# A change to a kernel

A Trainium2 kernel in raw Bass for eight cores. Each change is traced through the code before it is run; then its result is given, and at the end why.

## The inputs

From the reference program:

~~~python
D_MODEL = 1024
BATCH = 8
SEQ = 8192
DEPTH = 1
EPS = 1e-6
D_FF = 2816
A_WIDTH = 1024
A_GROUPS = 8
A_GROUP_DIM = A_WIDTH // A_GROUPS
A_CHUNK = 128
B_HEADS = 4
B_KEY_DIM = D_MODEL // 2
B_VAL_DIM = D_MODEL
B_HEAD_K = B_KEY_DIM // B_HEADS
B_HEAD_V = B_VAL_DIM // B_HEADS
B_GATE_RANK = 16
B_GATE_TAU = 16.0
B_CHUNK = 64
IN_SIZES = (A_WIDTH, A_WIDTH,
            B_KEY_DIM, B_KEY_DIM,
            B_VAL_DIM, B_VAL_DIM,
            B_GATE_RANK,
            2 * D_MODEL)
D_IN = sum(IN_SIZES)
kernel_name = "hybrid_gmlp_gla_macaron_block"
def setup_inputs(seed: int = 0) -> dict:
    key = jax.random.key(seed)
    ks = iter(jax.random.split(key, 32))
    L = DEPTH
    def w(shape, fan_in):
        return jax.random.normal(next(ks), shape, jnp.float32) * fan_in ** -0.5
    def gain(shape):
        return 1.0 + 0.1 * jax.random.normal(next(ks), shape, jnp.float32)
    def small(shape, scale):
        return scale * jax.random.normal(next(ks), shape, jnp.float32)
    return {
        "x": jax.random.normal(next(ks), (BATCH, SEQ, D_MODEL), jnp.float32),
        "ffn1_norm": gain((L, D_MODEL)),
        "ffn1_w_in": w((L, D_MODEL, 2 * D_FF), D_MODEL),
        "ffn1_w_out": w((L, D_FF, D_MODEL), D_FF),
        "mix_norm": gain((L, D_MODEL)),
        "w_in": w((L, D_MODEL, D_IN), D_MODEL),
        "b_gate": small((L, 2 * D_MODEL), 0.1),
        "a_ln_gain": gain((L, A_WIDTH)),
        "a_ln_bias": small((L, A_WIDTH), 0.02),
        "a_w_s": w((L, A_GROUPS, A_CHUNK, A_CHUNK), A_CHUNK),
        "a_b_s": gain((L, A_GROUPS, A_CHUNK)),
        "b_w_alpha": w((L, B_GATE_RANK, B_KEY_DIM), B_GATE_RANK),
        "b_b_alpha": small((L, B_KEY_DIM), 0.5),
        "b_head_norm": gain((L, B_HEADS, B_HEAD_V)),
        "w_proj_a": w((L, A_WIDTH, D_MODEL), A_WIDTH),
        "w_proj_b": w((L, B_VAL_DIM, D_MODEL), B_VAL_DIM),
        "w_o": w((L, D_MODEL, D_MODEL), D_MODEL),
        "ffn2_norm": gain((L, D_MODEL)),
        "ffn2_w_in": w((L, D_MODEL, 2 * D_FF), D_MODEL),
        "ffn2_w_out": w((L, D_FF, D_MODEL), D_FF),
        "final_norm": gain((D_MODEL,)),
    }
~~~

## The kernel

This version passes the check below. Parts that the changes do not touch are left out, as marked.

~~~python
import numpy as np
from contextlib import ExitStack
import concourse.bass as bass
import concourse.mybir as mybir
from concourse.bass_utils import run_bass_kernel_spmd
F32 = mybir.dt.float32
BF16 = mybir.dt.bfloat16
AF = mybir.ActivationFunctionType
ALU = mybir.AluOpType
AX = mybir.AxisListType
D = 1024
DFF = 2816
# ... lines 13 to 24 left out
SHARED = {
    "v_setup": ("zero", "negh", "smask_1", "wm", "ws_part", "nba", "tabA", "t_zero", "ident", "hgh"),
    "v_norm": ("sums_read", "rs_part", "rs_moved", "rs_sum", "rs_spread", "rstd"),
    "v_first": ("in_scaled", "in_gated", "row_a_scaled", "row_a_out"),
# ... lines 29 to 75 left out
def write_program(nc, es, S, n_pass):
# ... lines 77 to 130 left out
    CN = {"F1": 0, "MX": 8, "F2": 16, "FIN": 24}
# ... lines 132 to 136 left out
    dcol = small[:, 32:48]
# ... lines 138 to 204 left out
    def tensor_program(e):
        held = [None] * 8
        turn = [0]
        def bank(mm, key, freed):
            b = turn[0] % 8
            turn[0] += 1
# ... lines 211 to 260 left out
        def row_a(m, blk):
            u = ("F1A", "f1o", m)
            W = weights(u)
            b = bank("row_a", (blk, m), ("row_a_out", blk, m))
# ... lines 265 to 278 left out
        def decay_alr(blk, hi):
            b = bank("alr_mm", (blk,), ("alr4", blk))
            e.wait_ge(*S.at("norm_h", "MX", blk, 7))
# ... lines 282 to 346 left out
        def mixer(p, hi):
            uk, uq = (p, "mw", MW["k"]), (p, "mw", MW["q"])
            W = weights(uk)
            for h in range(4):
                b = bank("k_mm", (p, h), ("k_dec", p, h))
                for kc in range(8):
                    if h == 0:
                        e.wait_ge(*S.at("norm_h", "MX", p, kc))
# ... lines 355 to 362 left out
            tok_pair(p, hi, 0, ("vb0", "vb1"), "vb_mm", "vb")
# ... lines 364 to 367 left out
            tok_pair(p, hi, 1, ("vb0", "vb1"), "vb_mm", "vb")
# ... lines 369 to 372 left out
            tok_pair(p, hi, 2, ("vb0", "vb1"), "vb_mm", "vb")
            kv(p, 1)
            scores(p, 3)
            tok_pair(p, hi, 3, ("vb0", "vb1"), "vb_mm", "vb")
            kv(p, 2)
            tok_pair(p, hi, 0, ("va0", "va1"), "va_mm", "va")
            kv(p, 3)
            for s in range(1, 4):
                tok_pair(p, hi, s, ("va0", "va1"), "va_mm", "va")
# ... lines 382 to 424 left out
        def decay(blk, hi, i):
            if i == 0:
                decay_alr(blk, hi)
            elif blk == 1:
                decay_heads(blk, (i - 1,))
            elif i == 1:
# ... lines 431 to 471 left out
        for _ in range(8):
# ... lines 473 to 498 left out
        for p in range(n_pass):
# ... lines 500 to 503 left out
            elif p == 1:
# ... lines 505 to 508 left out
            elif p < LAST:
# ... lines 510 to 536 left out
    def scalar_program(e):
        table = [None]
        turn = [0]
# ... lines 540 to 543 left out
        taken = [None] * 4
        def temp(what, key, freed):
            i = turn[0] % 4
            turn[0] += 1
            if taken[i]:
                e.wait_ge(*S.at(*taken[i]))
            taken[i] = freed
# ... lines 551 to 566 left out
        def silu_a(blk, c):
            tables("silu")
            i = S.get("tp", blk, c)
            e.wait_ge(*S.at("in_scaled", blk, c))
            e.activation(out=ta[:, i, :], in_=ta[:, i, :], func=AF.Silu).then_inc(*S.up("in_silu", blk, c))
        def decay_head(blk, h):
            t = temp("dec", (blk, h), ("scan", blk, h))
# ... lines 574 to 579 left out
        def decay_exp(blk, h):
            tables("exp")
            e.wait_ge(*S.at("scan", blk, h))
# ... lines 583 to 585 left out
        def vb(p, s, half):
            e.wait_ge(*S.at("vb_mm", p, s, half))
            e.copy(out=vbm[:, 2 * s + half, :], in_=ps[S.get("bank", "vb_mm", p, s, half)][:]).then_inc(
# ... lines 589 to 598 left out
        def va(p, s, half):
            tables("gelu")
            e.wait_ge(*S.at("va_mm", p, s, half))
            e.activation(out=Gv(s, half), in_=ps[S.get("bank", "va_mm", p, s, half)][:], func=AF.Gelu).then_inc(
# ... lines 603 to 607 left out
        def head_scale(p):
# ... lines 609 to 612 left out
            elif p:
# ... lines 614 to 616 left out
            e.wait_ge(*S.at("ss_ln", p))
            e.activation(out=rs[:], in_=rs[:], func=AF.Exp, scale=-0.5).then_inc(*S.up("ss_rs", p))
            e.wait_ge(*S.at("ss_rs", p))
            if p < 2:
                return
            e.dma_start(out=rs_d, in_=rs[0:128:32, :]).then_inc(*S.dma("rs_out", p))
        def head_copy(p, h):
            for q in range(2):
                ins = e.copy(out=rh(h)[32 * q:32 * q + 32, :], in_=rs[32 * h:32 * h + 32, :])
            ins.then_inc(*S.up("rh_s", p, h))
        def head_spread(p):
            e.wait_ge(*S.at("rs_out", p))
            e.dma_start(out=EEf[:, 2048:4096], in_=rs_d.rearrange("h n -> (h n)").partition_broadcast(128)).then_inc(
                *S.dma("rh", p))
        def r_tanh(p, t):
            tile = temp("r", (p, t), ("og", p, t))
            tables("gelu", "silu")
            e.wait_ge(*S.at("r_mm", p, t))
            e.activation(out=tile, in_=ps[S.get("bank", "r_mm", p, t)][:], func=AF.Tanh, scale=0.5).then_inc(
                *S.up("r_tanh", p, t))
        def u_gelu(p, m):
            t = temp("u", (p, m), ("u", p, m))
            tables("gelu")
            e.wait_ge(*S.at("u_mm", p, m))
            e.activation(out=t, in_=ps[S.get("bank", "u_mm", p, m)][:], func=AF.Gelu).then_inc(*S.up("u_gelu", p, m))
        def g_tanh(p, m, br):
            t = temp("g", (p, m, br), ("merged", p, m))
            tables("gelu", "silu")
            e.wait_ge(*S.at("g_mm", p, m, br))
            e.activation(out=t, in_=ps[S.get("bank", "g_mm", p, m, br)][:], func=AF.Tanh,
                         bias=bgh[:, 8 * br + m:8 * br + m + 1], scale=0.5).then_inc(*S.up("g_tanh", p, m, br))
        def silu(f, blk, c):
            t = temp("f", (f, blk, c), ("gated", f, blk, c))
            tables("silu")
            e.wait_ge(*S.at("fa_mm", f, blk, c))
            e.activation(out=t, in_=ps[S.get("bank", "fa_mm", f, blk, c)][:], func=AF.Silu).then_inc(
                *S.up("silu", f, blk, c))
        def norm_squares(kind, blk):
            for c in range(8):
                if kind == "F1":
                    ready = (f"x{buf(blk)}{c // 2}", blk)
                elif kind == "MX":
                    ready = ("row_a_out", blk, c) if blk < 3 else ("x_ffn", "F1", blk, c)
                elif kind == "F2":
                    ready = ("x_mix", blk, c)
                else:
                    ready = ("x_ffn", "F2", blk, c)
                square(kind, blk, c, ready)
                yield
        for c in range(8):
            e.wait_ge(*S.at(f"xp0{c}"))
            if c > 3:
                e.wait_ge(*S.at("sum0", c - 4))
            e.activation(out=ta[:, c % 4, :].bitcast(BF16)[:, 0:512], in_=X[0][:, c, :], func=AF.Square).then_inc(
                *S.up("sq0", c))
        tables("exp")
        e.wait_ge(*S.at("sum0", 7))
        e.activation(out=rstd[:], in_=ps[S.get("bank", "sum0")][:], func=AF.Ln, bias=eps_c, scale=1.0 / D).then_inc(
            *S.up("ln0"))
        e.wait_ge(*S.at("ln0"))
        e.activation(out=rstd[:], in_=rstd[:], func=AF.Exp, scale=-0.5).then_inc(*S.up("rstd0"))
        for c in range(3):
            square("F1A", 1, c, (f"xp1{c}",))
        silu_a(0, 0)
        silu_a(0, 1)
        for c in range(3, 8):
            square("F1A", 1, c, (f"xp1{c}",))
        silu_a(1, 0)
        silu_a(1, 1)
        for c in range(3):
            square("F1A", 2, c, (f"x2{c // 2}", 2))
        silu_a(0, 2)
        silu_a(0, 3)
        for c in range(3, 8):
            square("F1A", 2, c, (f"x2{c // 2}", 2))
        for blk, j in [(1, 1), (0, 2), (2, 0), (2, 1), (1, 2), (2, 2)] + \
                [(blk, j) for j in range(3, 11) for blk in range(3)]:
            silu_a(blk, 2 * j)
# ... lines 695 to 701 stand in the diff
            decay_exp(0, h)
# ... lines 703 to 710 stand in the diff
                e.wait_ge(*S.at("t_zero"))
            e.wait_ge(*S.at("q_dec", p, 0))
            e.copy(out=Sbf(0), in_=Tst[:].rearrange("p h n -> p (h n)")).then_inc(*S.up("sbf", p, 0, 3))
            vb(p, 0, 0)
# ... lines 715 to 730 stand in the diff
                va(p, s, 1)
            for t in range(8):
                o_square(p, t)
                r_tanh(p, t)
            head_scale(p)
            if p >= 2:
                fill = norm_squares("F1", p + 1) if not last else norm_squares("F2", p - 1)
            for m in range(8):
                if early and m < 4:
                    head_copy(p, m)
                u_gelu(p, m)
                if not early and m == 0:
                    head_spread(p)
            for m in range(8):
                g_tanh(p, m, 0)
                g_tanh(p, m, 1)
                next(fill, None)
                next(fill, None)
                if p == 0 and m >= 5:
                    decay_head(1, m - 5)
                    decay_exp(1, m - 5)
            if p == 0:
                decay_head(1, 3)
                decay_exp(1, 3)
                continue
            if p == 1:
                silu("F2", 0, 0)
                for c in range(1, NF):
                    silu("F2", 0, c)
                    if c == 1:
                        fill = norm_squares("MX", 2)
                    next(fill, None)
                    next(fill, None)
                nxt = 2
            elif not last:
                fill = norm_squares("F2", p - 1)
                for c in range(NF):
                    silu("F1", p + 1, c)
                    if c > 0:
                        next(fill, None)
                        next(fill, None)
                for _ in norm_squares("MX", p + 1):
                    pass
                for c in range(NF):
                    silu("F2", p - 1, c)
                nxt = p + 1
            else:
                fill = norm_squares("F2", p)
                silu("F2", p - 1, 0)
                for c in range(1, NF):
                    silu("F2", p - 1, c)
                    next(fill, None)
                    next(fill, None)
                for _ in norm_squares("FIN", p - 1):
                    pass
                for c in range(NF):
                    silu("F2", p, c)
                break
            fill = norm_squares("FIN", p - 1)
            next(fill)
            for h in range(4):
                decay_head(nxt, h)
                decay_exp(nxt, h)
                next(fill)
            for _ in fill:
                pass
        x = X[buf(LAST)]
        for m in range(4):
            square("END", LAST, m, ("x_ffn", "F2", LAST, m))
        for half in range(2):
            tk = slice(half * 256, half * 256 + 256)
            for m in range(4, 8):
                t = temp("end", (half, m), ("end_add", half, m))
                e.wait_ge(*S.at("x_end", half, m))
                e.activation(out=t[:, 0:256], in_=x[:, m, tk], func=AF.Square).then_inc(*S.up("end_square", half, m))
            tables("exp")
            e.wait_ge(*S.at("end_sum", half))
            e.activation(out=rstd[:, tk], in_=ps[S.get("bank", "end_sum", half)][:, 0:256], func=AF.Ln, bias=eps_c,
                         scale=1.0 / D).then_inc(*S.up("end_ln", half))
            e.wait_ge(*S.at("end_ln", half))
            e.activation(out=rstd[:, tk], in_=rstd[:, tk], func=AF.Exp, scale=-0.5).then_inc(*S.up("end_rstd", half))
    def vector_program(e):
        fill = [iter(())]
        norms = [0]
        tp = [0]
        def step(n=1):
            for _ in range(n):
                next(fill[0], None)
        def flush():
            for _ in fill[0]:
                pass
        def sq_add(kind, blk, c):
            e.wait_ge(*S.at("square", kind, blk, c))
            if c > 1:
                e.wait_ge(*S.at("sq_add", kind, blk, c - 1))
            e.tensor_tensor(out=acc[:], in0=acc[:], in1=tq[:, c % 2, :], op=ALU.add).then_inc(
                *S.up("sq_add", kind, blk, c))
        def sums_to_pool(kind, blk, t):
            n = norms[0]
            norms[0] += 1
            R = rq[:, 0:64]
            e.wait_ge(*S.at("sq_add", kind, blk, 7))
            e.transpose(out=t, in_=acc[:]).then_inc(*S.up("sums_read", n))
            e.wait_ge(*S.at("sums_read", n))
            e.tensor_reduce(out=R[:, 0:16], in_=t.rearrange("p (t n) -> p t n", t=16), axis=AX.X,
                            op=ALU.add).then_inc(*S.up("rs_part", n))
            e.wait_ge(*S.at("rs_part", n))
            for q in range(1, 4):
                ins = e.tensor_copy(out=R[0:32, 16 * q:16 * q + 16], in_=R[32 * q:32 * q + 32, 0:16])
            ins.then_inc(*S.up("rs_moved", n))
            e.wait_ge(*S.at("rs_moved", n))
            e.tensor_reduce(out=rq[0:32, 64:80], in_=R[0:32, :].rearrange("p (q t) -> p t q", q=4), axis=AX.X,
                            op=ALU.add).then_inc(*S.up("rs_sum", kind, blk))
        def scale_from_pool(kind, blk, t):
            e.wait_ge(*S.at("rs_pow", kind, blk))
            for q in range(1, 4):
                ins = e.tensor_copy(out=rq[32 * q:32 * q + 32, 64:80], in_=rq[0:32, 64:80])
            ins.then_inc(*S.up("rs_spread", kind, blk))
            e.wait_ge(*S.at("rs_spread", kind, blk))
            e.transpose(out=t.rearrange("p (t n) -> p t n", t=16),
                        in_=rq[:, 64:80].unsqueeze(2).to_broadcast([128, 16, 32])).then_inc(*S.up("rstd", kind, blk))
        def norm(kind, blk, hi=None):
            x = X[buf(blk)]
            for c in range(1, 8):
                sq_add(kind, blk, c)
                yield
            sums_to_pool(kind, blk, rstd[:])
            yield
            yield
            yield
            scale_from_pool(kind, blk, rstd[:])
            yield
            e.wait_ge(*S.at("rstd", kind, blk))
            for c in range(8):
                dst = x[:, c, :] if hi is None else H[hi][:, c, :]
                e.scalar_tensor_tensor(out=dst, in0=x[:, c, :], scalar=cols[:, CN[kind] + c:CN[kind] + c + 1],
                                       in1=rstd[:], op0=ALU.mult, op1=ALU.mult).then_inc(*S.up("norm_h", kind, blk, c))
                if hi is not None or c % 2:
                    yield
        def raw_h(blk, c, arrived):
            e.wait_ge(*S.at(*arrived))
            e.tensor_scalar(out=Hx[blk][:, c, :], in0=X[blk][:, c, :], scalar1=cols[:, c:c + 1], scalar2=None,
                            op0=ALU.mult).then_inc(*S.up("raw_h", blk, c))
        def cast_piece(j, c):
            e.wait_ge(*S.at(f"wf{c}", j))
            e.tensor_copy(out=ring[:, j, 512 * c:512 * c + 512], in_=EEf[:, 512 * c:512 * c + 512]).then_inc(
                *S.up("w_cast", j, c))
        def in_scale(blk, c):
            i = tp[0] % 4
            tp[0] += 1
            S.put(("tp", blk, c), i)
            e.wait_ge(*S.at("in_a", blk, c))
            e.tensor_tensor(out=ta[:, i, :], in0=ps[S.get("bank", "in_a", blk, c)][:], in1=rs0[blk],
                            op=ALU.mult).then_inc(*S.up("in_scaled", blk, c))
        def in_gate(blk, c):
            e.wait_ge(*S.at("in_silu", blk, c))
            e.wait_ge(*S.at("in_b", blk, c))
# ... lines 888 to 894 stand in the diff
                            op=ALU.mult).then_inc(*S.up("row_a_scaled", blk, m))
            e.wait_ge(*S.at("row_a_scaled", blk, m))
            e.scalar_tensor_tensor(out=X[blk][:, m, :], in0=ta[:, i, :], scalar=0.5, in1=X[blk][:, m, :],
                                   op0=ALU.mult, op1=ALU.add).then_inc(*S.up("row_a_out", blk, m))
        def alr_copy(blk):
            e.wait_ge(*S.at("alr_mm", blk))
            e.tensor_copy(out=alr4, in_=ps[S.get("bank", "alr_mm", blk)][:]).then_inc(*S.up("alr4", blk))
            e.wait_ge(*S.at("alr4", blk))
            e.tensor_tensor(out=alr4[0:32, :], in0=alr4[0:32, :], in1=alr4[32:64, :], op=ALU.add)
            e.tensor_tensor(out=alr4[64:96, :], in0=alr4[64:96, :], in1=alr4[96:128, :], op=ALU.add).then_inc(
                *S.up("alr2", blk))
            e.wait_ge(*S.at("alr2", blk))
            e.tensor_tensor(out=alr[0:32, :], in0=alr4[0:32, :], in1=alr4[64:96, :], op=ALU.add).then_inc(
                *S.up("alr1", blk))
            e.wait_ge(*S.at("alr1", blk))
            for h in range(1, 4):
                ins = e.tensor_copy(out=alr[32 * h:32 * h + 32, :], in_=alr[0:32, :])
            ins.then_inc(*S.up("alr", blk))
        def scan(blk, h):
            e.wait_ge(*S.at("dec_ln", blk, h))
            e.tensor_tensor_scan(out=E2(h), data0=smask[:], data1=ta[:, S.get("ta", "dec", blk, h), :], initial=0.0,
                                 op0=ALU.mult, op1=ALU.add).then_inc(*S.up("scan", blk, h))
        def chunk_decay(blk, h):
            e.wait_ge(*S.at("e1", blk, h))
            e.tensor_copy(out=dcol[:, 4 * h:4 * h + 4],
                          in_=E1(h).rearrange("p (s n) -> p s n", s=4)[:, :, 127]).then_inc(*S.up("dcol", blk, h))
        def x_row(done, mm, mmkey, dst):
            e.wait_ge(*S.at(mm, *mmkey))
            e.scalar_tensor_tensor(out=dst, in0=ps[S.get("bank", mm, *mmkey)][:], scalar=0.5, in1=dst,
                                   op0=ALU.mult, op1=ALU.add).then_inc(*S.up(*done))
        def gated(f, blk, c):
            e.wait_ge(*S.at("silu", f, blk, c))
            e.wait_ge(*S.at("fb_mm", f, blk, c))
            e.tensor_tensor(out=Bt[:, c, :], in0=ps[S.get("bank", "fb_mm", f, blk, c)][:],
                            in1=ta[:, S.get("ta", "f", f, blk, c), :], op=ALU.mult).then_inc(
                                *S.up("gated", f, blk, c))
        def score_mask(p, s):
            e.wait_ge(*S.at("sc_mm", p, s))
            e.tensor_tensor(out=scm(s).rearrange("p (h n) -> p h n", h=4),
                            in0=ps[S.get("bank", "sc_mm", p, s)][:].rearrange("p (h n) -> p h n", h=4),
                            in1=mask1[:].unsqueeze(1).to_broadcast([128, 4, 128]), op=ALU.mult).then_inc(
                                *S.up("scm", p, s))
        def state(p, s):
            for h in range(4):
                if h % 2 == 0:
                    e.wait_ge(*S.at("kv_mm", p, s, h // 2))
                e.wait_ge(*S.at("sbf", p, s, h if s else 3))
                sc = 1.0 if s == 0 else dcol[:, 4 * h + s - 1:4 * h + s]
                o = (h % 2) * 256
                e.scalar_tensor_tensor(out=Tst[:, h, :], in0=Tst[:, h, :], scalar=sc,
                                       in1=ps[S.get("bank", "kv_mm", p, s, h // 2)][:, o:o + 256],
                                       op0=ALU.mult, op1=ALU.add).then_inc(*S.up("t_new", p, s, h))
        def ln_stats(p, s):
            for half in range(2):
                e.wait_ge(*S.at("va", p, s, half))
                ins = e.bn_stats(out=bn6(s)[:, 6 * half:6 * half + 6], in_=Gv(s, half))
            ins.then_inc(*S.up("bn", p, s))
            e.wait_ge(*S.at("bn", p, s))
            e.bn_aggr(out=mv(s), in_=bn6(s)).then_inc(*S.up("mv", p, s))
        def ln_apply(p, s):
            e.wait_ge(*S.at("ln_pow", p, s))
            e.tensor_scalar(out=uT[:, :, tok(s)], in0=G2(s).rearrange("p (g n) -> p g n", g=8),
                            scalar1=mv(s)[:, 0:1], scalar2=mv(s)[:, 1:2], op0=ALU.subtract,
                            op1=ALU.mult).then_inc(*S.up("ln", p, s))
        def r_gated(p, t):
            tile = ta[:, S.get("ta", "r", p, t), :]
            e.wait_ge(*S.at("r_tanh", p, t))
            e.scalar_tensor_tensor(out=tile, in0=tile, scalar=1.0, in1=ps[S.get("bank", "r_mm", p, t)][:], op0=ALU.add,
                                   op1=ALU.mult).then_inc(*S.up("r_gated", p, t))
            e.wait_ge(*S.at("r_gated", p, t))
            e.wait_ge(*S.at("o_sq", p, t))
            e.wait_ge(*S.at("ln", p, t // 2))
            e.tensor_tensor(out=Gt(t), in0=ps[S.get("bank", "o_mm", p, t)][:], in1=tile, op=ALU.mult).then_inc(
                *S.up("og", p, t))
        def head_copies(p):
            e.wait_ge(*S.at("ss_rs", p))
            for h in range(4):
                for q in range(2, 4):
# ... lines 973 to 1007 left out
        def mix_rows(p):
            for m in range(8):
                x_row(("x_mix", p, m), "wo_mm", (p, m), X[buf(p)][:, m, :])
                step()
# ... lines 1012 to 1048 left out
        scale_from_pool("F1A", 2, rs0[2])
        e.wait_ge(*S.at("rstd", "F1A", 2))
        for blk, j in [(0, 2), (2, 0), (2, 1), (1, 2), (2, 2)] + [(blk, j) for j in range(3, 11) for blk in range(3)]:
            for c in (2 * j, 2 * j + 1):
                in_scale(blk, c)
                in_gate(blk, c)
        def constants():
            e.memset(smask[:], 1.0).then_inc(*S.up("smask_1"))
            e.wait_ge(*S.at("smask_1"))
            e.memset(smask[:].rearrange("p (s n) -> p s n", s=4)[:, :, 0:1], 0.0)
            e.wait_ge(*S.at("c_walr"))
            e.tensor_copy(out=walr[:].rearrange("p k n -> p (k n)"), in_=walr_st)
            e.wait_ge(*S.at("c_wal"))
            e.tensor_copy(out=wal4[:], in_=wal_st)
            e.wait_ge(*S.at("c_umask"))
            e.tensor_copy(out=mask1[:], in_=u_st)
            e.tensor_copy(out=ident[:, 0:1], in_=u_st[:, 0:1])
            e.tensor_tensor(out=ident[:, 1:128], in0=u_st[:, 1:128], in1=u_st[:, 0:127], op=ALU.subtract).then_inc(
                *S.up("ident"))
            e.tensor_scalar(out=hgh, in0=cols[:, CN_HG:CN_HG + 8], scalar1=0.5, scalar2=None, op0=ALU.mult).then_inc(
                *S.up("hgh"))
            e.tensor_scalar(out=bgh, in0=cols[:, CN_BG:CN_BG + 16], scalar1=0.5, scalar2=None, op0=ALU.mult)
            e.tensor_scalar(out=nba, in0=cols[:, CN_BA:CN_BA + 4], scalar1=-1.0, scalar2=None, op0=ALU.mult).then_inc(
                *S.up("nba"))
            yield
            e.wait_ge(*S.at("c_wst"))
            e.tensor_tensor(out=wm.rearrange("p (g n) -> p g n", g=8), in0=wst.rearrange("p (g n) -> p g n", g=8),
                            in1=u_st.unsqueeze(1).to_broadcast([128, 8, 128]), op=ALU.mult).then_inc(*S.up("wm", 0))
            e.wait_ge(*S.at("wm", 0))
            e.tensor_copy(out=WsTm[:].rearrange("p g n -> p (g n)"), in_=wm)
            for part in range(3):
                if part:
                    e.wait_ge(*S.at("wm", part))
                e.tensor_copy(out=ws_parts[part], in_=wm).then_inc(*S.up("ws_part", part))
                if part < 2:
                    e.wait_ge(*S.at("ws_part", part))
                    e.tensor_tensor(out=wm, in0=wm, in1=ws_parts[part], op=ALU.subtract).then_inc(
                        *S.up("wm", part + 1))
                yield
            e.wait_ge(*S.at("ws_sum"))
            e.wait_ge(*S.at("c_bs"))
            for g in range(8):
                ins = e.scalar_tensor_tensor(
                    out=tabA[:, g, :], in0=ps[S.get("bank", "ws_sum", g // 4)][:, (g % 4) * 128:(g % 4) * 128 + 128],
                    scalar=cols[:, CN_LB + g:CN_LB + g + 1], in1=tabA[:, g, :], op0=ALU.mult, op1=ALU.add)
            ins.then_inc(*S.up("tabA"))
            yield
        made = constants()
        for m in range(5):
            for blk in range(3):
                row_a(m, blk)
            next(made, None)
            if m > 0:
                sq_add("MX", 0, m)
        for m in (5, 6, 7):
            row_a(m, 0)
            sq_add("MX", 0, m)
        def rest(kind, blk, hi):
            x = X[buf(blk)]
            sums_to_pool(kind, blk, rstd[:])
            yield
            scale_from_pool(kind, blk, rstd[:])
            e.wait_ge(*S.at("rstd", kind, blk))
            yield
            for c in range(8):
                e.scalar_tensor_tensor(out=H[hi][:, c, :], in0=x[:, c, :],
                                       scalar=cols[:, CN[kind] + c:CN[kind] + c + 1], in1=rstd[:], op0=ALU.mult,
                                       op1=ALU.mult).then_inc(*S.up("norm_h", kind, blk, c))
            yield
        fill[0] = rest("MX", 0, 0)
        step()
        row_a(5, 1)
        step()
        step()
        row_a(5, 2)
        row_a(6, 1)
        row_a(6, 2)
        for _ in made:
# ... lines 1127 to 1138 stand in the diff
            if p == 0:
                fill[0] = norm("MX", 1, 1)
            elif p == 1:
                fill[0] = norm("F2", 0, 1 - hp)
            for h in range(4):
                e.wait_ge(*S.at("k_mm", p, h))
# ... lines 1145 to 1157 stand in the diff
            state(p, 0)
            score_mask(p, 2)
            step(2)
            state(p, 1)
            score_mask(p, 3)
            step(2)
            state(p, 2)
            step()
            ln_stats(p, 0)
            state(p, 3)
            ln_apply(p, 0)
            for s in range(1, 4):
                step(2)
                ln_stats(p, s)
                ln_apply(p, s)
            flush()
            for t in range(8):
                r_gated(p, t)
            for m in range(8):
                spatial(p, m)
                if early and m == 0:
                    head_copies(p)
                u_gated(p, m)
                if m > 2:
                    o_scaled(p, m - 3)
            for t in range(5, 8):
                o_scaled(p, t)
            if p >= 2:
                fill[0] = norm("F1", p + 1, 1 - hp) if not last else norm("F2", p - 1, 1 - hp)
            for m in range(8):
                branch(p, m, 0)
                step(2)
                branch(p, m, 1)
                merge(p, m)
                step(2 if m > 3 else 0)
                if p == 0 and m == 3:
                    alr_copy(1)
                if p == 0 and m >= 5:
                    scan(1, m - 5)
                    chunk_decay(1, m - 5)
            flush()
            if p == 0:
                scan(1, 3)
                chunk_decay(1, 3)
                mix_rows(0)
                hp = 1
                continue
            if p == 1:
                gated("F2", 0, 0)
                mix_rows(1)
                fill[0] = norm("MX", 2, hp)
                for c in range(1, NF):
                    gated("F2", 0, c)
                    step(2)
                flush()
                prev, nxt, hn = 0, 2, hp
            elif not last:
                gated("F1", p + 1, 0)
                mix_rows(p)
                fill[0] = norm("F2", p - 1, hp)
                for c in range(1, NF):
                    gated("F1", p + 1, c)
                    step(2)
                flush()
                fill[0] = norm("MX", p + 1, 1 - hp)
                for m in range(8):
                    x_row(("x_ffn", "F1", p + 1, m), "row_mm", ("F1", p + 1, m), X[buf(p + 1)][:, m, :])
                    if m > 0:
                        step()
                for c in range(NF):
                    gated("F2", p - 1, c)
                    step(2)
                flush()
                prev, nxt = p - 1, p + 1
                hp = 1 - hp
            else:
                gated("F2", p - 1, 0)
                mix_rows(p)
                fill[0] = norm("F2", p, hp)
                for c in range(1, NF):
                    gated("F2", p - 1, c)
                    step(2)
                flush()
                fill[0] = norm("FIN", p - 1)
                for m in range(8):
                    x_row(("x_ffn", "F2", p - 1, m), "row_mm", ("F2", p - 1, m), X[buf(p - 1)][:, m, :])
                    if m > 0:
                        step()
                for c in range(NF):
                    gated("F2", p, c)
                    step(2)
                flush()
                break
            fill[0] = norm("FIN", prev)
            for m in range(8):
# ... lines 1253 to 1255 left out
                if 2 <= m <= 5:
                    scan(nxt, m - 2)
                    chunk_decay(nxt, m - 2)
                    step()
# ... lines 1260 to 1270 left out
                if m > 4:
                    end_add(e, half, m - 1)
            end_add(e, half, 7)
        for half in range(2):
            tk = slice(half * 256, half * 256 + 256)
            e.wait_ge(*S.at("end_rstd", half))
            for c in range(8):
                e.scalar_tensor_tensor(out=x[:, c, tk], in0=x[:, c, tk], scalar=cols[:, 24 + c:25 + c],
                                       in1=rstd[:, tk], op0=ALU.mult, op1=ALU.mult).then_inc(*S.up("end_h", half, c))
    def end_add(e, half, m):
        tk = slice(half * 256, half * 256 + 256)
        t = ta[:, S.get("ta", "end", half, m), 0:256]
        e.wait_ge(*S.at("end_square", half, m))
        if half == 0 and m == 4:
            e.wait_ge(*S.at("sq_add", "END", LAST, 3))
        if m > 4:
            e.wait_ge(*S.at("end_add", half, m - 1))
        if m < 7:
            e.tensor_tensor(out=acc[:, tk], in0=acc[:, tk], in1=t, op=ALU.add).then_inc(*S.up("end_add", half, m))
        else:
            ins = e.tensor_tensor(out=tq[:, half, :].bitcast(BF16)[:, 0:256], in0=acc[:, tk], in1=t, op=ALU.add)
            ins.then_inc(*S.up("end_add", half, 7))
            S.same(("end_sq", half), ("end_add", half, 7))
    def gpsimd_program(e):
        convs = [("mw", j) for j in range(20)] + [("f2i", j) for j in range(11)] + [("f2o", j) for j in range(8)]
        made = [0]
        def convert(n, *after):
            for _ in range(n):
                if made[0] == len(convs):
                    return
                i = made[0]
                kind, j = convs[i]
                made[0] += 1
                e.wait_ge(*S.at(*after))
                if i >= 8:
                    e.wait_ge(*S.at("cv", *convs[i - 8]))
                w = w_src[kind].shape[-1]
                ins = e.dma_start(out=w_scr[kind][j][:, 0:w], in_=w_src[kind][j])
                ins.then_inc(*S.dma(f"cv{i % 8}", i))
                S.same(("cv", kind, j), (f"cv{i % 8}", i))
        def cast_load(i):
            u = units[i]
            n = w_src[u[1]].shape[-1]
            s = i % NRING
            if i >= NRING:
                e.wait_ge(*S.at("unit", *units[i - NRING]))
                e.wait_ge(*S.at("kept", *units[i - NRING]))
            e.dma_start(out=ring[:, s, 0:n], in_=w_src[u[1]][u[2]]).then_inc(*S.dma(f"wc{s}", i))
            S.same(("w_in",) + u, (f"wc{s}", i))
        def row_scale(kind, blk):
            r = rq[0:32, 64:80]
            e.wait_ge(*S.at("rs_sum", kind, blk))
            e.tensor_scalar(out=r, in0=r, scalar1=1.0 / D, scalar2=EPS, op0=ALU.mult, op1=ALU.add).then_inc(
                *S.up("rs_mean", kind, blk))
            e.wait_ge(*S.at("rs_mean", kind, blk))
            e.tensor_tensor(out=r, in0=r, in1=negh[0:32, :], op=ALU.pow).then_inc(*S.up("rs_pow", kind, blk))
        def inv_sqrt(ap, add, n, ready, done):
            e.wait_ge(*S.at(*ready))
            e.tensor_scalar(out=ap, in0=ap, scalar1=add, scalar2=None, op0=ALU.add).then_inc(*S.up("var_eps", *done))
            e.wait_ge(*S.at("var_eps", *done))
            e.tensor_tensor(out=ap, in0=ap, in1=negh[:, 0:n], op=ALU.pow).then_inc(*S.up(*done))
        e.wait_ge(*S.at("negh"))
        row_scale("F1A", 1)
        e.wait_ge(*S.at("in_b", 0, 3))
        cast_load(2)
        cast_load(3)
        row_scale("F1A", 2)
        for j in range(11):
            convert(1, "in_b", 2, 2 * j + 1)
            cast_load(j + 4)
        for m in range(5):
            if 15 + m < 19:
                e.wait_ge(*S.at("row_a", 2, m))
                cast_load(15 + m)
            convert(1, "row_a", 2, m)
        row_scale("MX", 0)
        convert(1, "row_a", 2, 5)
        convert(1, "row_a", 2, 6)
# ... lines 1349 to 1363 stand in the diff
                e.tensor_scalar(out=Tst[:, h, :], in0=Tst[:, h, :], scalar1=dcol[:, 4 * h + 3:4 * h + 4], scalar2=1.0,
                                op0=ALU.mult, op1=ALU.mult).then_inc(*S.up("t_scaled", p, h))
            for s in range(1, 4):
                inv_sqrt(mv(s)[:, 1:2], EPS, 1, ("mv", p, s), ("ln_pow", p, s))
            if early:
                convert(1, "r_mm", p, 1)
            if early:
                convert(1, "u_mm", p, 0)
                for m in (0, 3, 5):
                    convert(1, "pb_mm", p, m)
            if p == 1:
                convert(1, "fb_mm", "F2", 0, 1)
                convert(1, "fb_mm", "F2", 0, 4)
                row_scale("MX", 2)
                for c in (9, 13, 17, 20):
                    convert(1, "fb_mm", "F2", 0, c)
            elif p > 1 and not last:
                row_scale("F1", p + 1)
                row_scale("F2", p - 1)
                row_scale("MX", p + 1)
            elif last:
                row_scale("F2", p - 1)
                row_scale("F2", p)
                row_scale("FIN", p - 1)
    def sync_program(e):
        at_ = [0]
        def keep(i):
            u = units[i]
            n = w_src[u[1]].shape[-1]
            if i < 2:
                e.wait_ge(*S.at("w_cast", i, 7))
            else:
                e.wait_ge(*S.at("w_in", *u))
            e.dma_start(out=w_scr[u[1]][u[2]][:, 0:n], in_=ring[:, i % NRING, 0:n]).then_inc(
                *S.dma(f"ws{i % NRING}", i))
            S.same(("kept",) + u, (f"ws{i % NRING}", i))
        seen = set()
        def load_to(*upto):
            while at_[0] <= place[upto]:
                i = at_[0]
                at_[0] += 1
                u = units[i]
                n = w_src[u[1]].shape[-1]
                old = units[i - NRING]
                e.wait_ge(*S.at("unit", *old))
                if old[0] == "F1A":
                    e.wait_ge(*S.at("kept", *old))
                if u[1:] not in seen:
                    seen.add(u[1:])
                    if u[1] in ("f1i", "f1o"):
                        e.wait_ge(*S.at("kept", "F1A", u[1], u[2]))
                    else:
                        e.wait_ge(*S.at("cv", u[1], u[2]))
                e.dma_start(out=ring[:, i % NRING, 0:n], in_=w_scr[u[1]][u[2]][:, 0:n]).then_inc(
                    *S.dma(f"w{i % NRING}", i))
                S.same(("w_in",) + u, (f"w{i % NRING}", i))
        def load_x(blk):
            for q in range(4):
                if blk > 2:
                    e.wait_ge(*S.at(f"y{buf(blk)}{q}", blk - 3))
                e.dma_start(out=X[buf(blk)][:, 2 * q:2 * q + 2, :].rearrange("p c n -> p (c n)"),
                            in_=x_d[blk, q]).then_inc(*S.dma(f"x{buf(blk)}{q}", blk))
                S.same((f"x{buf(blk)}{q}", blk), (f"x{buf(blk)}{q}", blk))
        def store_y(blk):
            for q in range(4):
                e.wait_ge(*S.at("norm_h", "FIN", blk, 2 * q + 1))
                e.dma_start(out=y_d[blk, q], in_=X[buf(blk)][:, 2 * q:2 * q + 2, :].rearrange("p c n -> p (c n)")
                            ).then_inc(*S.dma(f"y{buf(blk)}{q}", blk))
        e.dma_start(out=cols[:], in_=cols_d).then_inc(*S.dma("c_cols"))
        for c in range(8):
            e.dma_start(out=X[0][:, c, :], in_=x_d[0, c // 2, :, (c % 2) * T:(c % 2) * T + T]).then_inc(
                *S.dma(f"xp0{c}"))
            e.dma_start(out=EEf[:, 512 * c:512 * c + 512], in_=wf_d[0, c]).then_inc(*S.dma(f"wf{c}", 0))
        for c in range(8):
            e.dma_start(out=X[1][:, c, :], in_=x_d[1, c // 2, :, (c % 2) * T:(c % 2) * T + T]).then_inc(
                *S.dma(f"xp1{c}"))
        load_x(2)
        e.dma_start(out=tabA[:].rearrange("p g n -> p (g n)"), in_=bs_d).then_inc(*S.dma("c_bs"))
# ... lines 1442 to 1489 left out
def build_nc(n_tok=SEQ):
    assert n_tok % T == 0 and n_tok // T >= 4
    known = None
    for _ in range(2):
# ... lines 1494 to 1506 left out
def make_in_maps(inputs, n_tok=SEQ, n_cores=8):
# ... lines 1508 to 1536 left out
    for name in MW_NAMES:
        if name in starts:
            mix.append(_tiles(win, starts[name] + ar(512)))
        elif name[0] == "g":
# ... lines 1541 to 1543 left out
        elif name[0] == "p":
# ... lines 1545 to 1583 left out
~~~

## The check

Each version is built for the chip and then run in the instruction-level simulator with its race detector on. The run must end, and the outputs must be finite and agree with the reference within bounds. A version can fail by a data race, a semaphore race, a deadlock, NaN or inf, wrong values, a read of memory that it has not written, or a refusal by the build. The simulator fills memory that was never written with NaN and refuses most reads of bytes that still belong to an earlier tile. The race detector takes semaphore waits and drains, with what follows from them, as order. Queue order serves between TensorE's matmuls and transposes, except in the row-tile case below; on another engine it does not order a compute instruction's write after an earlier compute instruction's read, whatever the distance. It also counts as data races, when nothing orders them, two engines on one PSUM bank and 32-partition quadrant, reads included; two matmuls from different row tiles of one tiling mode into one bank and quadrant; and two Pool instructions in which different Q7 cores both read or both write the same 16 partitions, the cores being counted from each operand's start partition. A wait on an engine's compute instruction covers its earlier compute instructions. Most reads of SBUF or PSUM bytes last written under another tensor's name are refused, padding included.

## Change 1, to the kernel above

~~~diff
--- before.py
+++ after.py
@@ -695,7 +695,8 @@
             silu_a(blk, 2 * j + 1)
         for c in range(8):
             square("MX", 0, c, ("row_a_out", 0, c))
-        taken[:] = [("row_a_out", 2, 7)] * 4
+        taken[:] = [("row_a_out", 2, 7)] * 2 + [("row_a_out", 2, 4)] * 2
+        turn[0] = 2
         for h in range(4):
             decay_head(0, h)
         for h in range(4):
@@ -703,8 +704,6 @@
         for p in range(n_pass):
             early, last = p < 2, p == LAST
             fill = norm_squares("MX", 1) if p == 0 else norm_squares("F2", 0) if p == 1 else iter(())
-            for _ in fill:
-                pass
             if p > 0:
                 e.wait_ge(*S.at("t_scaled", p - 1, 3))
             else:
@@ -715,16 +714,24 @@
             vb(p, 0, 1)
             k_copy(p, 0)
             k_copy(p, 1)
+            next(fill, None)
+            next(fill, None)
             vb(p, 1, 0)
             vb(p, 1, 1)
             k_copy(p, 2)
             k_copy(p, 3)
+            next(fill, None)
+            next(fill, None)
             state(p, 0)
             vb(p, 2, 0)
             vb(p, 2, 1)
+            next(fill, None)
+            next(fill, None)
             state(p, 1)
             vb(p, 3, 0)
             vb(p, 3, 1)
+            next(fill, None)
+            next(fill, None)
             state(p, 2)
             for s in range(4):
                 va(p, s, 0)
@@ -888,7 +895,7 @@
             e.tensor_tensor(out=hid[blk][c], in0=ps[S.get("bank", "in_b", blk, c)][:],
                             in1=ta[:, S.get("tp", blk, c), :], op=ALU.mult).then_inc(*S.up("in_gated", blk, c))
         def row_a(m, blk):
-            i = tp[0] % 4
+            i = tp[0] % (4 if m < 5 else 2)
             tp[0] += 1
             e.wait_ge(*S.at("row_a", blk, m))
             e.tensor_tensor(out=ta[:, i, :], in0=ps[S.get("bank", "row_a", blk, m)][:], in1=rs0[blk],
@@ -1127,12 +1134,12 @@
             pass
         alr_copy(0)
         row_a(7, 1)
+        scan(0, 0)
+        scan(0, 1)
         row_a(7, 2)
+        scan(0, 2)
+        scan(0, 3)
         e.memset(Tst[:].rearrange("p h n -> p (h n)"), 0.0).then_inc(*S.up("t_zero"))
-        for h in range(4):
-            scan(0, h)
-        for h in range(4):
-            chunk_decay(0, h)
         hp = 0
         for p in range(n_pass):
             early, last = p < 2, p == LAST
@@ -1145,13 +1152,18 @@
                 e.wait_ge(*S.at("e2", p, h))
                 e.tensor_tensor(out=kp(h), in0=ps[S.get("bank", "k_mm", p, h)][:], in1=E2(h), op=ALU.mult).then_inc(
                     *S.up("k_dec", p, h))
-                step()
+                if not early:
+                    step()
             for h in range(4):
                 e.wait_ge(*S.at("q_mm", p, h))
                 e.scalar_tensor_tensor(out=qo(h), in0=ps[S.get("bank", "q_mm", p, h)][:], scalar=QSCALE, in1=E1(h),
                                        op0=ALU.mult, op1=ALU.mult).then_inc(*S.up("q_dec", p, h))
-                step()
-            step(2)
+                if p == 0:
+                    chunk_decay(0, h)
+                if not early:
+                    step()
+            if not early:
+                step(2)
             score_mask(p, 0)
             score_mask(p, 1)
             step(2)
@@ -1349,15 +1361,15 @@
         convert(1, "dec_mm", 0, 3)
         for p in range(n_pass):
             early, last = p < 2, p == LAST
-            if p == 0:
-                row_scale("MX", 1)
-            elif p == 1:
-                row_scale("F2", 0)
+            if early:
+                convert(1, "vb_mm", p, 1, 1)
+                if p == 0:
+                    row_scale("MX", 1)
+                else:
+                    row_scale("F2", 0)
+                convert(1, "va_mm", p, 0, 1)
             else:
                 row_scale("FIN", p - 2)
-            if early:
-                convert(1, "vb_mm", p, 1, 1)
-                convert(1, "va_mm", p, 0, 1)
             inv_sqrt(mv(0)[:, 1:2], EPS, 1, ("mv", p, 0), ("ln_pow", p, 0))
             for h in range(4):
                 e.wait_ge(*S.at("t_new", p, 3, h))
~~~

### Trace

1. Hunks in order.
- Scalar, `taken[:] = ...`, `turn[0] = 2`: the `ta` slots of the four block-0 decay temporaries become 2, 3, 0, 1, with two different release keys.
- Scalar, start of pass: the `for _ in fill: pass` drain goes, so the eight squares (`tq`, `acc`) of passes 0 and 1 no longer run at once.
- Scalar, mixer part: four pairs of `next(fill, None)` are added among `vb`, `k_copy` and `state`.
- Vector, `row_a`: the `ta` slot is `tp % 2` for m >= 5.
- Vector, before the passes: `scan(0, 0)` and `scan(0, 1)` go before `row_a(7, 2)`, and the block-0 `chunk_decay` calls leave.
- Vector, k and q loops: `step()` is skipped for early passes, and `chunk_decay(0, h)` follows `q_dec` in pass 0.
- Pool: for early passes `row_scale` moves between `convert(1, "vb_mm", p, 1, 1)` and `convert(1, "va_mm", p, 0, 1)`.

2. Slots in `row_a`. With 66 `in_scale` calls before, `row_a(m, blk)` for m < 5 has tp = 66 + 3m + blk. So (4,0) is 78, slot 2; (4,1) is 79, slot 3; (4,2) is 80, slot 0. The nine calls with m >= 5 run tp 81 to 89, slots 1, 0, 1, ..., 1.
Can a write overtake the read of the slot two calls earlier? The call in between executes `e.wait_ge(*S.at("row_a_scaled", blk, m))`, and that wait covers the earlier `row_a_out` instruction, which is the reader. From 80 (slot 0) to 81 (slot 1) the slots differ. That line orders the reuse.

3. Release keys on Scalar. Assuming no `temp` call before this point, as in the printed lines, head 0 takes slot 2 and head 1 slot 3, each waiting for `("row_a_out", 2, 4)`. The last users of slots 2 and 3 are tp 78 and 79, and `row_a_out` of block 2, m = 4 is tp 80, later on the same engine. Heads 2 and 3 take slots 0 and 1 after `("row_a_out", 2, 7)`, tp 89, the last call of all. The keys match the modulus.

4. Early scans. Does `scan(0, 0)` before `row_a(7, 2)` close a circle? It waits for `dec_ln` of head 0, which comes from Scalar after the squares of block 0 and `row_a_out` (2, 4); both are earlier on Vector. `scan(0, 2)` needs slot 0, released by `row_a_out` (2, 7), and stands after `row_a(7, 2)`. No printed line closes a circle here. The bank turns of `dec_mm` and what `E2` overlays are in omitted lines.

5. `chunk_decay(0, h)` after `q_dec`. Formerly its `e.wait_ge(*S.at("e1", blk, h))` preceded the q loop in pass 0, and `q_dec` itself waits only for `q_mm`. Is `E1(h)` ready? The k loop already waited for `("e2", p, h)`. The Exp lines are left out; if `E1` is made from the scan in `E2` before `E2` is overwritten in place, that wait covers `e1` too.
On Vector, `dcol` is first read by `state(p, 1)`, after its wait for `("sbf", p, s, h)` with s = 1. That copy appears to follow `t_new` of s = 0, which lies behind `chunk_decay` on Vector.

6. Steps of the generator on Vector, pass 0. `fill[0] = norm("MX", 1, 1)`. Its yields are: calls 1 to 7, `sq_add` for c = 1 to 7; call 8, `sums_to_pool`; calls 9 and 10, empty; call 11, `scale_from_pool`; from call 12, the `norm_h` products.
The k and q loops and the `step(2)` after them now make no call, since `early` is true. What remains:
- after `score_mask(p, 1)`: `step(2)`, calls 1 and 2;
- after `score_mask(p, 2)`: `step(2)`, calls 3 and 4;
- after `score_mask(p, 3)`: `step(2)`, calls 5 and 6;
- after `state(p, 2)`: `step()`, call 7;
- then `ln_stats(p, 0)`, `state(p, 3)`, `ln_apply(p, 0)`;
- then, for s = 1, `step(2)`: calls 8 and 9.
So `sums_to_pool`, which holds the only `S.up("rs_sum", "MX", 1)`, is issued after `ln_apply(0, 0)`. In the earlier code, eight calls in the k and q loops had already reached it.

7. Scalar squares against these steps. Squares 0 and 1 come after `k_copy(p, 1)`, 2 and 3 after `k_copy(p, 3)`, 4 and 5 after `vb(p, 2, 1)`, 6 and 7 after `vb(p, 3, 1)`. Call 2 waits for square 2, before Vector's `state(0, 0)`. Scalar reaches square 2 without needing `t_new`, as its own `state(p, 0)` stands after squares 2 and 3. Call 4 needs square 4, which follows Scalar's `state(p, 0)`, served by Vector's `state(0, 0)` before it. Calls 6 and 7 need squares 6 and 7, after Scalar's `state(p, 1)`, served likewise. The printed lines show no circle among these; the bank turns of the omitted Tensor lines remain unread.

8. Pool against call 8. What must Pool finish before `ln_apply(0, 0)` can start? Vector executes `e.wait_ge(*S.at("ln_pow", p, s))` with s = 0. That key is raised by `inv_sqrt(mv(0)[:, 1:2], EPS, 1, ("mv", p, 0), ("ln_pow", p, 0))`. On Pool, in order, pass 0 is: `convert` after `vb_mm`, `row_scale("MX", 1)`, `convert` after `va_mm`, then that `inv_sqrt`.
`row_scale` begins with `e.wait_ge(*S.at("rs_sum", kind, blk))`. The Trainium skill states for the GpSimd queue that it is strict FIFO, so nothing behind this wait starts before it is met.
Vector is then at `ln_apply(0, 0)`, waiting for `ln_pow`. Pool is at `row_scale("MX", 1)`, waiting for `rs_sum`, which Vector issues only at call 8, behind `ln_apply(0, 0)`. The circle is closed.

9. Can another increment satisfy Pool's wait? `rs_sum` shares a semaphore with `sums_read`, `rs_part`, `rs_moved`, `rs_spread` and `rstd` in `v_norm`. All of these for block 1 are raised in `sums_to_pool` and `scale_from_pool`, also at call 8 or later, and those of `rest("MX", 0, 0)` are counted before. No other norm lies between. `flush()` cannot help either, standing after the s loop. Pass 1 has the same order with `norm("F2", 0, 1 - hp)` and `row_scale("F2", 0)`, but pass 0 is met first.

10. Weighing. Slot reuse, release keys and the moved decay reads hold on the printed lines; what `E2` overlays stays unseen and is at most a possible race. The circle of step 8 rests on printed lines only and holds on every schedule: Vector stops in pass 0 at `ln_apply(0, 0)` and Pool at `row_scale("MX", 1)`. The forecast is a deadlock.

Verdict before the run: it deadlocks (chance of passing: 3 in 100).

### Result

The version failed with a data race.

~~~text
RaceCondition: Single-core race (core 0)
WRITE(sb_EE) without proper synchronization with prior op READ(sb_EE) which is DVE instruction #325, but this WRITE is only synchronized with DVE instructions through #324.
Prior Instruction I-44534 : DVE TensorCopy out=[dt.float32@sb_small_set+32:[[176, 128], [1, 4]]] in=[dt.float32@sb_EE_set+127:[[4096, 128], [128, 4]]]  update:S[dcol]++1
Current Instruction I-36938 : ACT TensorCopy out=[dt.bfloat16@sb_EE_set:[[8192, 128], [1, 1024]]] in=[dt.float32@sb_Tst_set:[[1024, 128], [1, 1024]]]  update:S[sbf]++1
~~~

## Trying a fix

DVE #325 reads sb_EE at +127, four columns 128 apart, into sb_small+32: `chunk_decay(0, 0)`, from `E1(0)`. The ACT write of 1024 bfloat16 into sb_EE is `Sbf(0)`, on the same bytes. Scalar waits for `q_dec` of head 0, #324, and the change placed `chunk_decay(0, h)` behind `q_dec`; formerly it preceded it. Each head's chunk decay must precede its `q_dec`, whose wait then covers the read without another wait. The circle of step 8 stands too: seven generator calls precede `ln_apply(p, 0)`, while `rs_sum` needs the eighth and Pool's `row_scale` stands before the `inv_sqrt` that raises `ln_pow`. Early passes, both 0 and 1, need one more call there; this keeps the new Pool order.

~~~diff
--- before.py
+++ after.py
@@ -1156,9 +1156,9 @@
                     step()
             for h in range(4):
+                if p == 0:
+                    chunk_decay(0, h)
                 e.wait_ge(*S.at("q_mm", p, h))
                 e.scalar_tensor_tensor(out=qo(h), in0=ps[S.get("bank", "q_mm", p, h)][:], scalar=QSCALE, in1=E1(h),
                                        op0=ALU.mult, op1=ALU.mult).then_inc(*S.up("q_dec", p, h))
-                if p == 0:
-                    chunk_decay(0, h)
                 if not early:
                     step()
@@ -1175,5 +1175,5 @@
             step(2)
             state(p, 2)
-            step()
+            step(2 if early else 1)
             ln_stats(p, 0)
             state(p, 3)
~~~

The wait for `q_dec` now covers the chunk decay of the same head, so `Sbf(0)` cannot overtake it. The eighth generator call needs only `sq_add` 7, already made by call 7, and lets Pool pass `row_scale` before Vector reaches `ln_apply(p, 0)`. Later passes keep their single step. The remaining risk lies in left-out lines: the waits inside `square`, the bank turns on Tensor and buffers overlaid by the later squares. It is moderate. Chance of passing: 80 in 100.

The patched version passed the check.

The run confirms both hunks together, each untested alone: the race is gone and pass 0 and pass 1 run through; the patched version was not run on a chip. The patch cures the race by program order, with no added wait. The try says that each chunk decay must precede its `q_dec`; that is stricter than needed, since a Scalar wait for `dcol` of head 0 before the copy into `Sbf(0)` would order this pair as well. The second hunk gives up a little of the deferral: `sums_to_pool` again precedes `ln_apply(p, 0)` in early passes. Moving the first `inv_sqrt` before `row_scale` on Pool is another place to mend the circle; it was not run.

## Why change 1 failed

The rule that decides the race is the check's own: a wait on an engine's compute instruction covers that instruction and its earlier compute instructions, never a later one. Before the change the `chunk_decay(0, h)` loop stood ahead of the passes, so Scalar's `e.wait_ge(*S.at("q_dec", p, 0))` covered its reads as well. For the circle the rule is that an in-order engine must not wait for a count whose producer stands behind something this engine has yet to release.

A chip could be harmed by the race too: the Trainium skill's overview calls unsynchronised access by independent engines a real hazard, and nothing printed orders the copy after the read. `dcol` could take zeros from the copied state in place of the chunk decays; no chip run shows this.

The trace in hindsight. Step 5 went wrong. It asked who writes `E1(h)` before `chunk_decay` and who reads `dcol` after it, but not who overwrites `E1(h)` next. Printed code raised that question: Scalar runs `e.wait_ge(*S.at("q_dec", p, 0))` before `e.copy(out=Sbf(0), ...)`. `q_dec` does not write `Tst`, so the wait must protect something that `q_dec` or an earlier Vector instruction uses, and `E1(0)` is an input of `q_dec`. The definitions of `E1` and `Sbf` are left out; that the two share bytes is known from the message.

Step 10 repeated the error by saying that the moved decay reads hold; it confined a possible race to what `E2` overlays, and its forecast named the deadlock alone. A smaller slip is in step 4, which places the squares of block 0 on Vector; they are Scalar instructions, and only the `row_a_out` results that they wait for stand earlier on Vector. The racing copy stands at the front of pass 0, before the circle, so the race was reported first.

The circle of steps 6 to 9 holds on the printed lines: seven calls come before `ln_apply(p, 0)`, and `sums_to_pool` is call 8. No run reached it, since the failing version stopped at the race and the patched version, with `step(2 if early else 1)`, makes call 8 in time.

To carry over. When a read is moved past an instruction whose semaphore another engine awaits before overwriting a shared buffer, the old wait no longer covers the read. Check that the overwriting engine is still ordered after it, by a wait on the read itself or on a compute instruction behind it on the same engine, or by other waits that lead there. An otherwise unexplained wait before a write is a reason to ask which buffer it protects.
